# A change to a kernel

A Trainium2 kernel in Tile. Each change is traced through the code before it is run; then its result is given, and at the end why.

## The inputs

From the reference program:

~~~python
D_MODEL = 1024
BATCH = 1
SEQ = 512
DEPTH = 2
HEAD_DIM = 64
D_FF = 2816
ROPE_THETA = 10000.0
NORM_EPS = 1e-6
NEG_INF = -1e30
A_HEADS = 4
A_VDIM = 2 * HEAD_DIM
A_OUT = A_HEADS * A_VDIM
A_QBLOCK = 128
A_SIZES = (2 * A_HEADS * HEAD_DIM, 2 * A_HEADS * HEAD_DIM, A_OUT)
A_COLS = sum(A_SIZES)
B_HEADS = 8
B_DIM = B_HEADS * HEAD_DIM
B_W_RANK = 64
B_A_RANK = 64
B_G_RANK = 128
B_GN_EPS = 64e-5
B_SIZES = (B_DIM, B_DIM, B_DIM, B_W_RANK, B_A_RANK, B_G_RANK)
B_COLS = sum(B_SIZES)
AB_COLS = A_COLS + B_COLS
C_HEADS = 8
C_KV_GROUPS = 2
C_HPG = C_HEADS // C_KV_GROUPS
C_OUT = C_HEADS * HEAD_DIM
C_KVW = C_KV_GROUPS * HEAD_DIM
CMP_BLOCK = 32
CMP_STRIDE = 16
CMP_HIDDEN = 256
SLC_BLOCK = 64
N_SELECT = 16
WINDOW = 512
C_QBLOCK = 64
FORCE_BONUS = 1e4
C_SIZES = (C_OUT, C_KVW, C_KVW, C_KVW, C_KVW, C_KVW, C_KVW, 3 * C_HEADS)
C_COLS = sum(C_SIZES)
D_HEADS = 4
D_QK = 64
D_V = 128
D_OUT = D_HEADS * D_V
D_CHUNK = 64
D_CONV = 4
D_COLS = sum(D_SIZES)
~~~

The reference program's inputs, by name, type and shape:

~~~text
x: float32 [1, 512, 1024]
ffa_norm: float32 [2, 1024]
ffa_gate: float32 [2, 1024, 2816]
ffa_up: float32 [2, 1024, 2816]
ffa_down: float32 [2, 2816, 1024]
mix_norm: float32 [2, 1024]
ffb_norm: float32 [2, 1024]
ffb_gate: float32 [2, 1024, 2816]
ffb_up: float32 [2, 1024, 2816]
ffb_down: float32 [2, 2816, 1024]
ab_w_in: float32 [1, 1024, 3328]
ab_w_out: float32 [1, 1024, 1024]
diff_lam: float32 [1, 4, 64]
diff_subln: float32 [1, 128]
rwkv_mu: float32 [1, 1792]
rwkv_w0: float32 [1, 512]
rwkv_w2: float32 [1, 64, 512]
rwkv_a0: float32 [1, 512]
rwkv_a2: float32 [1, 64, 512]
rwkv_g2: float32 [1, 128, 512]
rwkv_kk: float32 [1, 512]
rwkv_ka: float32 [1, 512]
rwkv_rk: float32 [1, 8, 64]
rwkv_lnw: float32 [1, 512]
rwkv_lnb: float32 [1, 512]
cd_w_in: float32 [1, 1024, 2848]
cd_w_out: float32 [1, 1024, 1024]
nsa_pe_k: float32 [1, 32, 64]
nsa_w1_k: float32 [1, 2048, 256]
nsa_w2_k: float32 [1, 256, 64]
nsa_pe_v: float32 [1, 32, 64]
nsa_w1_v: float32 [1, 2048, 256]
nsa_w2_v: float32 [1, 256, 64]
mlstm_conv_w: float32 [1, 4, 512]
mlstm_conv_b: float32 [1, 512]
mlstm_ig_b: float32 [1, 4]
mlstm_fg_b: float32 [1, 4]
mlstm_norm: float32 [1, 512]
final_norm: float32 [1024]
~~~

## The kernel

This version passes the check below. Parts that the changes do not touch are left out, as marked.

~~~python
import math
from contextlib import ExitStack, contextmanager
import numpy as np
import concourse.bass as bass
import concourse.tile as tile
from concourse import mybir
F32 = mybir.dt.float32
FR = mybir.dt.float32r
BF = mybir.dt.bfloat16
AF = mybir.ActivationFunctionType
ALU = mybir.AluOpType
AX = mybir.AxisListType
P = 128
T = 512
NT = T // P
D = 1024
KD = D // P
DFF = 2816
NF = DFF // P
HF = NF // 2
EPS = 1e-6
NEG = -1e30
LC = 64
NCH = T // LC
EH = math.exp(-0.5)
N_CMP = 31
LEVELS = (2, 4, 8, 16)
def _rope(pos):
    inv = (10000.0 ** (-np.arange(0, 64, 2, dtype=np.float32) / 64)).astype(np.float32)
    ang = np.asarray(pos, np.float32)[:, None] * inv[None, :]
    ang = np.concatenate([ang, ang], axis=-1).astype(np.float32)
    sgn = np.concatenate([-np.ones(32, np.float32), np.ones(32, np.float32)])
    cos, sin = np.cos(ang).T, np.sin(ang).T
    return np.tile(cos, (2, 1)), np.tile(sin, (2, 1)), np.tile(sin * sgn[:, None], (2, 1))
def _pack(parts):
    cols, at = [], {}
    n = 0
    for name, a in parts:
        a = np.asarray(a, np.float32).reshape(P, -1)
        at[name] = (n, a.shape[1])
        n += a.shape[1]
        cols.append(a)
    return np.ascontiguousarray(np.concatenate(cols, axis=1)), at
def _constants():
    p = np.arange(P)
    c128 = np.arange(P)
    s, t = (p % LC)[:, None], np.arange(LC)[None, :]
    main = [
        ("ident", np.eye(P)),
        ("ones", np.ones((P, P))),
        ("causal", np.where(c128[None, :] <= p[:, None], 0.0, NEG)),
        ("causal_t", np.where(p[:, None] <= c128[None, :], 0.0, NEG)),
    ]
    cos, sin, sins = _rope(np.arange(T))
    rope = [("cos", cos), ("sin", sins)]
    rwkv = [
# ... lines 57 to 61 left out
        ("reset", np.tile((np.arange(T) % LC != 0), (P, 1))),
# ... lines 63 to 73 left out
    ]
    return {"main": _pack(main), "rope": _pack(rope), "rwkv": _pack(rwkv), "nsa": _pack(nsa)}
CONST = _constants()
HALF = (slice(0, 64), slice(64, 128))
LAM0 = 0.8 - 0.6 * math.exp(-0.3 * 0)
H64 = lambda ap: ap.rearrange("p (c t) -> p c t", t=LC)
BUFS = {
# ... lines 81 to 88 left out
AHEAD = {"inv": 500, "chain": 1000}
# ... lines 90 to 97 left out
class Trunk:
    def __init__(self, ctx, tc, a):
        self.tc, self.nc, self.a = tc, tc.nc, a
        nc = self.nc
        pool = lambda name, bufs, **kw: ctx.enter_context(tc.tile_pool(name=name, bufs=bufs, **kw))
        self.cp = pool("cp", 1)
        self.xp = pool("xp", KD)
        self.xwp = pool("xwp", KD)
        self.raw = pool("raw", BUFS["raw"])
        self.wsp = pool("wsp", BUFS["wsp"])
        self.tmp = pool("tmp", BUFS["tmp"])
        self.ps = None
        self.x, self.vecs = [None] * KD, {}
        self.xw = [None] * KD
        self.rstd = None
        self.table, self.looked_up = None, []
        arr, at = CONST["main"]
        main = self.cp.tile([P, arr.shape[1]], F32, name="c_main")
        self.main = lambda name: main[:, at[name][0]:at[name][0] + P]
        self.ident, self.ones, self.causal_t = self.main("ident"), self.main("ones"), self.main("causal_t")
        self.load_main = lambda c0, c1: nc.sync.dma_start(main[:, c0:c1], a["c_main"][:, c0:c1])
        self.eps = self.cp.tile([P, 1], F32, name="eps")
        nc.vector.memset(self.eps, EPS)
        self.identb = self.cp.tile([P, P], BF, name="identb")
        self.causal = self.cp.tile([P, 2 * P], BF, name="causal")
    @contextmanager
    def phase(self, name, **banks):
        with self.tc.tile_pool(name=name, bufs=1, reuse_waits="tile") as pool, \
                self.tc.tile_pool(name=name + "_ps", bufs=1, space=bass.MemoryType.PSUM, reuse_waits="tile") as ps:
            self.pool, self.ps, self.banks = pool, ps, banks
            yield pool
    def psum(self, tag="mm"):
        return self.ps.tile([P, T], F32, name="ps", tag="ps_" + tag, bufs=self.banks[tag])
    def temp(self):
        return self.tmp.tile([P, T], F32, name="t", tag="t")
    def tile(self, name, shape=(P, T), dt=F32):
        return self.pool.tile(list(shape), dt, name=name, bufs=BUFS.get(name, 1))
    def behind(self, ins, before):
        for b in before:
            self.tc.add_manual_dep(ins.ins, b.ins.name, mybir.DependencyInfo(
                mybir.DependencyClass.NoSync, mybir.DependencyReason.DATA), reason="table")
        return ins
    def act(self, *args, **kw):
        ins = self.nc.scalar.activation(*args, **kw)
        if self.table is not None:
            self.behind(ins, [self.table])
        self.looked_up.append(ins)
    def use_table(self, name):
        load = self.nc.scalar.preload_act_table_set(name)
        self.table = self.behind(load, self.looked_up)
        self.looked_up = []
    def log_exp_table(self):
        self.use_table("natural_log_exp_and_others")
    def load_const(self, pool, name):
        arr, at = CONST[name]
        t = pool.tile([P, arr.shape[1]], F32, name=f"c_{name}")
        self.nc.sync.dma_start(t, self.a[f"c_{name}"])
        return {k: t[:, o:o + n] for k, (o, n) in at.items()}, at
    def load_vectors(self, rows, dma):
        nc = self.nc
        total = sum(n for _, _, n in rows)
        vr = self.temp()[:, :P]
        n0 = 0
        for name, src, n in rows:
            dma(vr[n0:n0 + n, :], src)
            n0 += n
        p = self.psum()
        nc.tensor.transpose(p[:, :total], vr[:total, :], self.ident[:total, :total])
        vecs = self.cp.tile([P, total], F32, name="vecs_" + rows[0][0])
        nc.vector.tensor_copy(vecs, p[:, :total])
        n0 = 0
        for name, _, n in rows:
            self.vecs[name] = vecs[:, n0:n0 + n]
            n0 += n
    def late_vectors(self):
        a = self.a
        self.load_vectors([
            ("mix", a["mix_norm"].rearrange("l (r p) -> (l r) p", p=P), 16),
            ("ffb", a["ffb_norm"].rearrange("l (r p) -> (l r) p", p=P), 16),
            ("subln", a["diff_subln"], 1),
            ("mu", a["rwkv_mu"][0].rearrange("(r p) -> r p", p=P), 14),
            ("w0", a["rwkv_w0"][0].rearrange("(r p) -> r p", p=P), 4),
            ("a0", a["rwkv_a0"][0].rearrange("(r p) -> r p", p=P), 4),
            ("kk", a["rwkv_kk"][0].rearrange("(r p) -> r p", p=P), 4),
            ("ka", a["rwkv_ka"][0].rearrange("(r p) -> r p", p=P), 4),
            ("rk", a["rwkv_rk"][0].rearrange("(r h) p -> r (h p)", h=2), 4),
            ("lnw", a["rwkv_lnw"][0].rearrange("(r p) -> r p", p=P), 4),
            ("lnb", a["rwkv_lnb"][0].rearrange("(r p) -> r p", p=P), 4),
            ("cw", a["mlstm_conv_w"][0].rearrange("j (r p) -> (j r) p", p=P), 16),
            ("cb", a["mlstm_conv_b"][0].rearrange("(r p) -> r p", p=P), 4),
            ("mn", a["mlstm_norm"][0].rearrange("(r p) -> r p", p=P), 4),
        ], self.nc.gpsimd.dma_start)
    def vec(self, name, i):
        return self.vecs[name][:, i:i + 1]
    def mm3(self, out, w, x, start, stop):
        mm = self.nc.tensor.matmul
        mm(out, w[0], x[0], start=start, stop=False)
        mm(out, w[0], x[1], start=False, stop=False)
        mm(out, w[1], x[0], start=False, stop=stop)
    def weights(self, srcs, shape):
        nc = self.nc
        n = shape[0] * shape[1]
        view = lambda t: t[:, :n].rearrange("p (k c) -> p k c", k=shape[0])
        raw = self.raw.tile([P, D], F32, name="wraw")
        if sum(src.shape[-1] for _, src in srcs) < shape[1]:
            nc.gpsimd.memset(raw, 0.0)
        for c, src in srcs:
            nc.sync.dma_start(view(raw)[:, :, c:c + src.shape[-1]], src)
        hi = self.wsp.tile([P, D], FR, name="whi")
        lo = self.wsp.tile([P, D], FR, name="wlo")
        nc.scalar.activation(hi[:, :n], raw[:, :n], AF.Copy)
        nc.vector.tensor_sub(lo[:, :n], raw[:, :n], hi[:, :n].bitcast(F32))
        return view(hi), view(lo)
    def column_weights(self, w, *cols):
        if len(cols) == 1 and isinstance(cols[0], int):
            cols = ((0, cols[0], P),)
        return self.weights([(o, w[:, c:c + n].rearrange("(k p) c -> p k c", p=P)) for o, c, n in cols], (KD, P))
    def split_x(self, src, k, scale=None):
        nc = self.nc
        hi = self.xwp.tile([P, T], FR, name="xhi", tag="xhi")
        lo = self.xwp.tile([P, T], FR, name="xlo", tag="xlo")
        if scale is None:
            nc.scalar.activation(hi, src, AF.Copy)
            nc.vector.tensor_sub(lo, src, hi.bitcast(F32))
        else:
            nc.scalar.activation(hi, src, AF.Copy, scale=scale)
            nc.vector.scalar_tensor_tensor(lo, src, scale, hi.bitcast(F32), op0=ALU.mult, op1=ALU.subtract)
        return hi, lo
    def set_x(self, k, xt, norm=None):
        nc = self.nc
        self.x[k] = xt
        if norm is not None:
            self.xw[k] = self.split_x(xt, k, norm(k))
        sq = self.temp()
        nc.scalar.activation(sq, xt, AF.Square)
        if k == 0:
            self.acc = sq
        else:
            nc.vector.tensor_add(self.acc, self.acc, sq)
        if k == KD - 1 and norm is not None:
            p = self.psum()
            nc.tensor.matmul(p, self.ones, self.acc, start=True, stop=True)
            self.set_rstd(p)
    def set_rstd(self, p):
        nc = self.nc
        s = self.temp()
        self.act(s, p, AF.Sqrt, bias=self.eps, scale=1.0 / D)
        self.rstd = self.cp.tile([P, T], F32, name="rstd")
        nc.vector.reciprocal(self.rstd, s)
    def load_x(self, norm):
        nc, a = self.nc, self.a
        with self.phase("start", mm=8):
            self.load_main(0, P)
            xs = [self.tile("xi", (P, D)) for t in range(NT)]
            nc.sync.dma_start(xs[0], a["x"][0, :P, :])
            self.load_vectors([("ffa", a["ffa_norm"].rearrange("l (r p) -> (l r) p", p=P), 16)], nc.sync.dma_start)
            for t in range(1, NT):
                nc.sync.dma_start(xs[t], a["x"][0, t * P:(t + 1) * P, :])
            for k in range(KD):
                p = self.psum()
                for t in range(NT):
                    nc.tensor.transpose(p[:, t * P:(t + 1) * P], xs[t][:, k * P:(k + 1) * P], self.ident)
                self.x[k] = self.xp.tile([P, T], F32, name="x")
                nc.vector.tensor_copy(self.x[k], p)
                self.xw[k] = self.split_x(self.x[k], k, norm(k))
            self.load_main(P, 4 * P)
            nc.vector.tensor_copy(self.identb, self.ident)
            nc.vector.memset(self.causal[:, :P], 0.0)
            nc.vector.tensor_copy(self.causal[:, P:], self.main("causal"))
            p = self.psum()
            for k in range(KD):
                sq = self.temp()
                nc.scalar.activation(sq, self.x[k], AF.Square)
                nc.tensor.matmul(p, self.ones, sq, start=k == 0, stop=k == KD - 1)
            self.set_rstd(p)
    def ffn(self, wg, wu, wd, norm):
        nc = self.nc
        with self.phase("ffn", mm=8):
            if "mix" not in self.vecs:
                self.late_vectors()
            for half in range(2):
                hs = []
                for i in range(HF):
                    ft = half * HF + i
                    ws = [self.column_weights(w, ft * P) for w in (wg, wu)]
                    pg, pu = self.psum(), self.psum()
                    cut = KD - 1 if ft == 0 else KD
                    for k0, k1 in ((0, cut), (cut, KD)):
                        for p, w in zip((pg, pu), ws):
                            for k in range(k0, k1):
                                self.mm3(p, (w[0][:, k], w[1][:, k]), self.xw[k], k == 0, k == KD - 1)
                    g = self.tile("g")
                    nc.vector.tensor_mul(g, pg, self.rstd)
                    self.act(g, g, AF.Silu)
                    u = self.tile("u")
                    nc.vector.tensor_mul(u, pu, self.rstd)
                    nc.vector.tensor_mul(u, u, g)
                    hi, lo = self.tile("hhi", dt=FR), self.tile("hlo", dt=FR)
                    nc.scalar.activation(hi, u, AF.Copy)
                    nc.vector.tensor_sub(lo, u, hi.bitcast(F32))
                    hs.append((hi, lo))
                for dp in range(0, KD, 2):
                    pd = [self.psum(), self.psum()]
                    for i0 in range(0, HF, 4):
                        n = min(4, HF - i0)
                        r0 = (half * HF + i0) * P
                        w = self.weights([(0, wd[r0:r0 + n * P, dp * P:dp * P + 256].rearrange(
                            "(k p) c -> p k c", p=P))], (n, 256))
                        for j, p in enumerate(pd):
                            for i in range(n):
                                self.mm3(p, (w[0][:, i, j * P:j * P + P], w[1][:, i, j * P:j * P + P]), hs[i0 + i],
                                         i0 + i == 0, i0 + i == HF - 1)
                    for j, p in enumerate(pd):
                        x = self.x[dp + j]
                        nc.vector.scalar_tensor_tensor(x, p, 0.5, x, op0=ALU.mult, op1=ALU.add)
                        if half:
                            self.set_x(dp + j, x, norm)
    def project(self, *cols):
        w = self.column_weights(self.w_in, *cols)
        p = self.psum("mm")
        for k in range(KD):
            self.mm3(p, (w[0][:, k], w[1][:, k]), self.xw[k], k == 0, k == KD - 1)
        return p
    def scaled(self, name, *cols, scale=None):
        p = self.project(*cols)
        t = self.tile(name) if name else self.temp()
        if scale is None:
            self.nc.vector.tensor_mul(t, p, self.rstd)
        else:
            self.nc.vector.scalar_tensor_tensor(t, p, scale, self.rstd, op0=ALU.mult, op1=ALU.mult)
        return t
    def out_project(self, w, rows, outs, last, norm):
        nc = self.nc
        os_, ws = [], []
        ohi = self.wsp.tile([P, D], FR, name="whi")
        olo = self.wsp.tile([P, D], FR, name="wlo")
        for i, (r, o) in enumerate(zip(rows, outs)):
            hi, lo = ohi[:, i * T:(i + 1) * T], olo[:, i * T:(i + 1) * T]
            nc.scalar.activation(hi, o, AF.Copy)
            nc.vector.tensor_sub(lo, o, hi.bitcast(F32))
            os_.append((hi, lo))
            ws.append(self.weights([(0, w[r * P:(r + 1) * P, :].rearrange("p (k c) -> p k c", k=KD))], (KD, P)))
        for d in range(KD):
            p = self.psum("mm")
            for i, (ow, w_) in enumerate(zip(os_, ws)):
                self.mm3(p, (w_[0][:, d], w_[1][:, d]), ow, i == 0, i == len(rows) - 1)
            x = self.x[d]
            nc.vector.tensor_add(x, x, p)
            if last:
                self.set_x(d, x, norm)
    def rope(self, t, out_name, temp):
        nc = self.nc
        sw = self.tile(temp) if temp else self.temp()
        for b in range(4):
            nc.sync.dma_start(sw[b * 32:b * 32 + 32, :], t[(b ^ 1) * 32:(b ^ 1) * 32 + 32, :])
        out = self.tile(out_name)
        nc.vector.tensor_mul(sw, sw, self.trig["sin"])
        nc.vector.tensor_mul(out, t, self.trig["cos"])
        nc.vector.tensor_add(out, out, sw)
        return out
    def to_tokens(self, t, out, stream, rows=P):
        nc = self.nc
        p = self.psum(stream)
        for i in range(NT):
            nc.tensor.transpose(p[:, i * rows:(i + 1) * rows], t[:rows, i * P:(i + 1) * P], self.ident[:rows, :rows])
        nc.scalar.activation(out, p[:, :NT * rows].rearrange("p (a b) -> p a b", b=rows), AF.Copy)
        return out
    def to_columns(self, toks, stream):
        p = self.psum(stream)
        for i, t in enumerate(toks):
            self.nc.tensor.transpose(p[:, i * P:(i + 1) * P], t, self.ident)
        return p
    def softmax_rows(self, qs, k, i, z):
        nc = self.nc
        n, G = (i + 1) * P, len(qs)
        s = self.psum("s")
        if i < 2:
            nc.tensor.matmul(s[:, :G * n], self.identb, self.causal[:, None, 2 * P - n:].to_broadcast([P, G, n]),
                             start=True, stop=False)
            for j, q in enumerate(qs):
                nc.tensor.matmul(s[:, j * n:(j + 1) * n], q[:, i * P:n], k[:, :n], start=False, stop=j == G - 1)
        else:
            nc.tensor.matmul(s[:, :n], qs[0][:, i * P:n], k[:, :n], start=True, stop=False)
            nc.tensor.matmul(s[:, i * P:n], self.identb, self.causal[:, P:], start=False, stop=True)
        m = self.tile("sm_m", (P, 4))
        nc.vector.tensor_reduce(m[:, :G], s[:, :G * n].rearrange("p (h t) -> p h t", t=n), AX.X, ALU.max, negate=True)
        e = self.tile("sm_e")
        for j in range(G):
            self.act(e[:, j * n:(j + 1) * n], s[:, j * n:(j + 1) * n], AF.Exp, bias=m[:, j:j + 1], accum_out=z[:, j:j + 1])
        return e
    def transpose_rows(self, e, n, stream):
        nc = self.nc
        p = self.psum(stream)
        for j in range(n):
            nc.tensor.transpose(p[:, j * P:(j + 1) * P], e[:, j * P:(j + 1) * P], self.ident)
        t = self.tile("smT", (P, NT, P))
        nc.vector.tensor_copy(t[:, :n, :].rearrange("p a b -> p (a b)"), p[:, :n * P])
        return t
    def mix0(self, norm):
        a = self.a
        self.w_in, w_out = a["ab_w_in"][0], a["ab_w_out"][0]
        with self.phase("m0", **BANKS0):
            self.k0, _ = self.load_const(self.pool, "rwkv")
            self.trig, _ = self.load_const(self.pool, "rope")
            R, Dh, ob, oa = {}, {}, {}, {}
            self.diff_lambda()
            low = self.rwkv_low()
            for step, i in ORDER0:
                if step == "in":
                    R[i] = self.rwkv_in(i)
                elif step == "prep":
                    for _ in self.rwkv_prep(i, R[i], low):
                        pass
                elif step == "inv":
                    more = self.rwkv_prep(i + 1, R[i + 1], low) if i < 3 else iter(())
                    with self.tc.high_priority(AHEAD["inv"]):
                        for _ in self.rwkv_inverse(R[i]):
                            next(more, None)
                        for _ in more:
                            pass
                elif step == "chain":
                    with self.tc.high_priority(AHEAD["chain"]):
# ... lines 420 to 424 left out
                else:
                    self.out_project(w_out, (i, 4 + i), (oa[i], ob[i]), i == 3, norm)
    def shifted(self, c0, row, name):
        nc = self.nc
        p = self.project(c0)
        pr = self.tile("pr", (P, T + 1))
        nc.vector.memset(pr[:, 0:1], 0.0)
        nc.vector.tensor_mul(pr[:, 1:], p, self.rstd)
        t = self.temp()
        nc.scalar.activation(t, pr[:, :T], AF.Copy, scale=self.vec("mu", row))
        out = self.tile(name)
        nc.vector.scalar_tensor_tensor(out, pr[:, 1:], self.mu1[:, row:row + 1], t, op0=ALU.mult, op1=ALU.add)
        return out
    def rwkv_low(self):
        nc = self.nc
        self.mu1 = self.tile("mu1", (P, 14))
        nc.vector.tensor_scalar(self.mu1, self.vecs["mu"], -1.0, 1.0, op0=ALU.mult, op1=ALU.add)
        self.gneps = self.tile("gneps", (P, 2))
        nc.vector.memset(self.gneps[:, 0:1], 64e-5)
        nc.vector.memset(self.gneps[:, 1:2], 1e-12)
        wa = self.shifted(6 * T, 12, "wa")
        gl = self.shifted(6 * T + P, 13, "gl")
        self.act(wa[:64, :], wa[:64, :], AF.Tanh)
        self.act(gl, gl, AF.Sigmoid)
        return wa, gl
    def rwkv_in(self, hp):
        return {"in": [self.shifted((3 + i) * T + hp * P, 4 * i + hp, "rkv") for i in range(3)]}
    def rwkv_prep(self, hp, R, low):
        nc = self.nc
        mm = nc.tensor.matmul
        K0 = self.k0
        wa, gl = low
        cs = slice(hp * P, (hp + 1) * P)
        r, k, v = R["in"]
        wag = R["wag"] = self.tile("wag", (P, 2, P))
# ... lines 460 to 462 left out
        p = self.psum("pi")
        mm(p, wag[:64, 0, :], wa[:64, :], start=True, stop=True)
        sig = self.tile("tr")
        self.act(sig, p, AF.Sigmoid, bias=self.vec("w0", hp))
        p = self.psum("pi")
        mm(p, wag[64:, 0, :], wa[64:, :], start=True, stop=True)
        av = self.tile("tr")
        self.act(av, p, AF.Sigmoid, bias=self.vec("a0", hp))
        yield
        self.log_exp_table()
        s = self.tile("tr")
        nc.vector.tensor_tensor_scan(s, K0["reset"], sig, 0.0, ALU.mult, ALU.add)
        end = H64(s)[:, :, LC - 1:LC]
        pc = R["pc"] = self.tile("pc", (P, NCH))
        self.act(pc, end.rearrange("p c o -> p (c o)"), AF.Exp, scale=-EH)
        d = self.tile("tr")
        nc.vector.tensor_sub(H64(d), H64(s), end.to_broadcast([P, NCH, LC]))
        AR = R["AR"] = self.tile("AR", (P, NCH, P))
        BK = R["BK"] = self.tile("BK", (P, NCH, P))
        e = self.tile("tr")
# ... lines 483 to 487 left out
        sq = self.tile("tr")
        nc.scalar.activation(sq, k, AF.Square, scale=self.vec("kk", hp))
        p = self.psum("pi")
        mm(p, K0["blk"], sq, start=True, stop=True)
        yield
        self.act(sq, p, AF.Ln, bias=self.gneps[:, 1:2])
        self.act(sq, sq, AF.Exp, scale=-0.5)
        nc.vector.scalar_tensor_tensor(sq, k, self.vec("kk", hp), sq, op0=ALU.mult, op1=ALU.mult)
        nc.vector.scalar_tensor_tensor(AR[:, :, :LC], H64(sq), -1.0, H64(sig), op0=ALU.mult, op1=ALU.mult)
        nc.vector.tensor_mul(sq, sq, av)
        for j, h in enumerate(HALF):
            nc.vector.tensor_mul(BK[h, :, 64 * j:64 * j + 64], H64(sq)[h], H64(d)[h])
        nc.vector.tensor_scalar(av, av, 1.0, self.vec("ka", hp), op0=ALU.subtract, op1=ALU.mult)
        nc.vector.scalar_tensor_tensor(k, av, 1.0, k, op0=ALU.add, op1=ALU.mult)
# ... lines 502 to 505 left out
        p = self.psum("pi")
        mm(p, K0["blk"], r, start=True, stop=True)
        bonus = R["bonus"] = self.tile("bonus")
        nc.vector.tensor_mul(bonus, p, v)
    def rwkv_inverse(self, R):
        nc = self.nc
        mm = nc.tensor.matmul
        K0 = self.k0
        AR, BK = R["AR"], R["BK"]
# ... lines 515 to 518 left out
        for j, h in enumerate(HALF):
            Sa.append(self.tile(f"Sa{j}", square))
            Sr.append(self.tile(f"Sr{j}", square))
            for q in range(2):
                p = self.psum("pi")
                for c in range(4):
                    mm(p[:, c * P:(c + 1) * P], BK[h, 4 * q + c, :], AR[h, 4 * q + c, :], start=True, stop=True)
                for i, t in enumerate((Sa[j], Sr[j])):
                    nc.vector.tensor_mul(t[:, 4 * q:4 * q + 4, :],
                                         p.rearrange("p (c x) -> p c x", x=P)[:, :, i * LC:(i + 1) * LC],
                                         K0["score"][:, i * LC:(i + 1) * LC][:, None, :].to_broadcast([P, 4, LC]))
        A, X, Y = [self.tile(n, square) for n in "AXY"]
# ... lines 531 to 535 left out
        def products(lhs, rhs):
            p = self.psum("pi")
            for c in range(NCH):
                for h in HALF:
                    mm(p[h, c * LC:(c + 1) * LC], lhs[h, c, :], rhs[h, c, :], start=True, stop=True)
            return H64(p)
        for li in range(len(LEVELS)):
            yield
            p = products(A, X)
            W = self.tile("W", square)
            nc.vector.tensor_mul(W, p, bc(K0["lev"][:, li * LC:(li + 1) * LC]))
            p = products(Y, W)
            X2, Y2 = self.tile("X", square), self.tile("Y", square)
            nc.vector.tensor_add(X2, X, p)
            nc.vector.transpose(flat(Y2), flat(X2))
            X, Y = X2, Y2
# ... lines 552 to 554 left out
        Q = self.tile("Q", (P, NCH, 32))
        p = self.psum("pi")
        for c in range(NCH):
            for j in range(2):
                mm(p[hi[j], c * 32:(c + 1) * 32], Sa[j][lo[j], c, 32:], Y[lo[j], c, :32], start=True, stop=True)
        nc.vector.tensor_copy(Q[hi[0]], half(p, hi[0]))
        nc.scalar.activation(Q[hi[1]], half(p, hi[1]), AF.Copy)
        p = self.psum("pi")
        for c in range(NCH):
            for j in range(2):
                mm(p[lo[j], c * 32:(c + 1) * 32], Q[hi[j], c, :], X[hi[j], c, 32:], start=True, stop=True)
        nc.vector.tensor_copy(X[lo[0], :, 32:], half(p, lo[0]))
        nc.scalar.activation(X[lo[1], :, 32:], half(p, lo[1]), AF.Copy)
        R["X"] = X
    def rwkv_chain(self, hp, R, low):
        nc = self.nc
        mm = nc.tensor.matmul
        K0 = self.k0
        wa, gl = low
        AR, BK, Sa, Sr, X, pc = R["AR"], R["BK"], R["Sa"], R["Sr"], R["X"], R["pc"]
        v = R["in"][2]
        BT = self.tile("BT", (P, NCH, P))
        for q in range(2):
            p = self.psum("pc")
            for c in range(4):
                nc.tensor.transpose(p[:, c * P:(c + 1) * P], BK[:, 4 * q + c, :], self.ident)
            nc.scalar.activation(BT[:, 4 * q:4 * q + 4, :].rearrange("p c x -> p (c x)"), p, AF.Copy)
        UV = self.tile("UV", (P, NCH, P))
        vs = self.tile("tg").rearrange("p (m o t) -> p m o t", o=2, t=LC)
        v4 = v.rearrange("p (m o t) -> p m o t", o=2, t=LC)
        for o_ in range(2):
            nc.scalar.activation(vs[:, :, o_, :], v4[:, :, 1 - o_, :], AF.Copy)
        for w_, src in ((0, v), (1, vs.rearrange("p m o t -> p (m o t)"))):
            p = self.psum("pc")
            for m in range(4):
                nc.tensor.transpose(p[:, m * P:(m + 1) * P], src[:, m * P:(m + 1) * P], self.ident)
            p4 = p.rearrange("p (m x) -> p m x", x=P)
            UVm = UV.rearrange("p (m o) x -> p m o x", o=2)
            nc.vector.tensor_copy(UVm[64:, :, 1 - w_, :64], p4[64:, :, :64])
            nc.scalar.activation(UVm[:64, :, w_, 64:], p4[:64, :, 64:], AF.Copy)
        p = self.psum("pc")
        for c in range(NCH):
            for j, h in enumerate(HALF):
                kr = HALF[1 - j]
                mm(p[h, c * LC:(c + 1) * LC], Sa[j][kr, c, :], UV[kr, c, 64 * j:64 * j + 64], start=True, stop=True)
        BV = self.tile("BV")
        nc.scalar.activation(BV, p, AF.Copy)
        py = self.psum("py")
        S = S2 = None
        for c in range(NCH):
            w1 = BV[:, c * LC:(c + 1) * LC]
            if S is not None:
                pw = self.psum("pc")
                for j, h in enumerate(HALF):
                    mm(pw[h, :64], AR[h, c, :LC], S[h, :], start=True, stop=True)
                w2 = self.tile("w1", (P, LC))
                nc.vector.tensor_add(w2, pw[:, :64], w1)
                w1 = w2
            pu = self.psum("pc")
            for j, h in enumerate(HALF):
                mm(pu[h, :64], X[h, c, :], w1[h, :], start=True, stop=True)
            nc.vector.tensor_copy(UV[:64, c, :64], pu[:64, :64])
            nc.scalar.activation(UV[64:, c, 64:], pu[64:, :64], AF.Copy)
            if c < NCH - 1:
                ps = self.psum("pc")
                for j, h in enumerate(HALF):
                    mm(ps[h, :64], BT[:, c, 64 * j:64 * j + 64], UV[:, c, 64 * j:64 * j + 64], start=True, stop=True)
                S2 = self.tile("S", (P, LC))
                decay = pc[:, c + 1:c + 2]
                if S is None:
                    nc.vector.tensor_scalar(S2, ps[:, :64], decay, None, op0=ALU.mult)
                else:
                    sd = self.tile("Sq", (P, LC))
                    nc.scalar.activation(sd, S, AF.Copy, scale=decay)
                    nc.vector.scalar_tensor_tensor(S2, ps[:, :64], decay, sd, op0=ALU.mult, op1=ALU.add)
            for j, h in enumerate(HALF):
                mm(py[h, c * LC:(c + 1) * LC], UV[:, c, 64 * j:64 * j + 64], Sr[j][:, c, :], start=True, stop=S is None)
                if S is not None:
                    mm(py[h, c * LC:(c + 1) * LC], S[h, :], AR[h, c, LC:], start=False, stop=True)
            S = S2
        y, q = self.tile("tg"), self.tile("tg")
        nc.scalar.activation(y, py, AF.Copy)
        p = self.psum("pc")
        mm(p, K0["blk"], y, start=True, stop=True)
        nc.vector.scalar_tensor_tensor(y, p, -1.0 / 64, y, op0=ALU.mult, op1=ALU.add)
        nc.scalar.activation(q, y, AF.Square)
        p = self.psum("pc")
        mm(p, K0["blk"], q, start=True, stop=True)
        self.act(q, p, AF.Ln, bias=self.gneps[:, 0:1], scale=1.0 / 64)
        self.act(q, q, AF.Exp, scale=-0.5)
        nc.vector.scalar_tensor_tensor(y, y, self.vec("lnw", hp), q, op0=ALU.mult, op1=ALU.mult)
        nc.vector.scalar_tensor_tensor(y, y, self.vec("lnb", hp), R["bonus"], op0=ALU.add, op1=ALU.add)
        p = self.psum("pc")
        mm(p, R["wag"][:, 1, :], gl, start=True, stop=True)
        out = self.tile("ob")
        nc.vector.tensor_mul(out, p, y)
        return out
    def diff_lambda(self):
        nc, a = self.nc, self.a
        lm = self.temp()[:, :256].rearrange("p (j d) -> p j d", d=64)
        nc.sync.dma_start(lm, a["diff_lam"].rearrange("o j d -> o (j d)").to_broadcast([P, 256]).rearrange(
            "p (j d) -> p j d", d=64))
        ls = self.tile("ls", (P, 2))
# ... lines 658 to 660 left out
        self.nlam = self.tile("nlam", (P, 1))
        nc.vector.tensor_sub(self.nlam, ls[:, 1:2], ls[:, 0:1])
        nc.vector.tensor_scalar(self.nlam, self.nlam, -LAM0, None, op0=ALU.add)
        self.sub8 = self.tile("sub8", (P, 1))
        nc.vector.tensor_scalar(self.sub8, self.vec("subln", 0), 1.0 - LAM0, None, op0=ALU.mult)
    def diff_in(self, h):
        q = self.rope(self.scaled(None, h * P, scale=0.125), "qk", None)
        k = self.rope(self.scaled(None, T + h * P), "qk", None)
        v = self.to_tokens(self.scaled(None, 2 * T + h * P), self.tile("vtok", (P, NT, P)), "s")
        return q, k, v
    def diff_attend(self, q, k, v):
        nc = self.nc
        mm = nc.tensor.matmul
        on = self.tile("on", (P, NT, P))
        for i in range(NT):
            n = (i + 1) * P
            z = self.tile("z", (P, 2))
# ... lines 678 to 687 left out
            ss = self.tile("ss", (P, 1))
            junk = self.tile("junk", (P, P))
            nc.scalar.activation(junk, po[:, :P], AF.Square, accum_out=ss)
            self.act(ss, ss, AF.Ln, bias=self.eps, scale=1.0 / P)
            self.act(ss, ss, AF.Exp, scale=-0.5)
            nc.vector.tensor_scalar(on[:, i, :], po[:, :P], ss, None, op0=ALU.mult)
        p = self.to_columns([on[:, i, :] for i in range(NT)], "s")
        out = self.tile("oa")
        nc.vector.tensor_scalar(out, p, self.sub8, None, op0=ALU.mult)
        return out
    def mix1(self, norm):
        a = self.a
        self.w_in, w_out = a["cd_w_in"][0], a["cd_w_out"][0]
        with self.phase("m1", **BANKS1):
# ... lines 702 to 704 left out
            for step, i in ORDER1:
# ... lines 706 to 710 left out
                elif step == "v":
                    N["v", i] = self.to_tokens(self.scaled(None, (896, 1152)[i]), self.tile("nv", (P, NT, P)), "t")
# ... lines 713 to 738 left out
                elif step == "outm":
                    self.out_project(w_out, (4 + i, 5 + i), (om[i], om[i + 1]), False, norm)
                else:
                    self.out_project(w_out, (i, i + 1), (self.nsa_columns(N["on"], k) for k in (i, i + 1)), i == 2, norm)
    def mix1_gates(self):
        nc, a = self.nc, self.a
        g = self.scaled(None, (0, 1280, 24), (32, 2328, 4), (64, 2332, 4))
        bias = self.tile("gbias", (P, 1))
# ... lines 747 to 749 left out
        gt = self.to_tokens(g, self.tile("gt", (P, NT, 24)), "s", rows=24)
        li, lf = self.temp()[:4, :], self.temp()[:4, :]
        y, b = self.tile("pm")[:4, :], self.tile("dm")[:4, :]
        m = self.tile("fm", (4, T))
# ... lines 754 to 765 left out
        ccol = self.to_tokens(li, self.tile("ccol", (P, NT, 4)), "s", rows=4)
        mcol = self.to_tokens(b, self.tile("mcol", (P, NT, 4)), "s", rows=4)
        self.act(mcol, mcol, AF.Exp, scale=-1.0)
        return gt, m, ccol, mcol
    def mlstm_in(self, i):
        nc = self.nc
        p = self.project(1304 + i * P)
        pr = self.tile("cpr", (P, T + 3))
        nc.vector.memset(pr[:, :3], 0.0)
        nc.vector.tensor_mul(pr[:, 3:], p, self.rstd)
        t = self.tile("mqk")
        nc.scalar.activation(t, pr[:, :T], AF.Identity, scale=self.vec("cw", i), bias=self.vec("cb", i))
        for j in range(1, 4):
            nc.vector.scalar_tensor_tensor(t, pr[:, j:j + T], self.vec("cw", 4 * j + i), t, op0=ALU.mult, op1=ALU.add)
        return t
    def mlstm_values(self, h):
        v = self.scaled(None, 1816 + h * P)
        vt = self.tile("mvt", (P, NT, P + 1))
        self.nc.vector.memset(vt[:, :, P:], 1.0)
        self.to_tokens(v, vt[:, :, :P], "ms")
        return vt
    def mlstm_head(self, h, gates, qk, vt, og):
        nc = self.nc
        mm = nc.tensor.matmul
        _, m, ccol, mcol = gates
        rows = HALF[h % 2]
        q, k = qk[h // 2][rows], qk[2 + h // 2][rows]
        p = self.psum("ms")
        mm(p, self.ident[:4, h:h + 1].to_broadcast([4, P]), m, start=True, stop=True)
        pm = self.tile("pm")
        nc.scalar.activation(pm, p, AF.Copy)
        dm = self.tile("dm")
        nc.vector.tensor_sub(dm.rearrange("p (a b) -> p a b", b=P), pm.rearrange("p (a b) -> p a b", b=P),
                             self.causal_t[:, None, :].to_broadcast([P, NT, P]))
        ws = []
        for r in range(NT):
            s0 = r * P
            w = self.tile("mw")
# ... lines 804 to 807 left out
            p = self.psum("ms")
            mm(p[:, s0:], k[:, s0:s0 + P], q[:, s0:], start=True, stop=True)
            nc.vector.scalar_tensor_tensor(w[:, s0:], p[:, s0:], 0.125, w[:, s0:], op0=ALU.mult, op1=ALU.mult)
            ws.append(w)
        hn = self.tile("hn", (P, NT, P))
        z = self.tile("mz", (P, 2, NT))
        for s in range(NT):
# ... lines 815 to 822 left out
            junk = self.tile("junk", (P, P))
            nc.scalar.activation(junk, hn[:, s, :], AF.Square, accum_out=z[:, 1, s:s + 1])
        self.act(z[:, 1, :], z[:, 1, :], AF.Ln, bias=self.eps, scale=1.0 / P)
        self.act(z[:, 1, :], z[:, 1, :], AF.Exp, scale=-0.5)
        nc.vector.tensor_mul(hn, hn, z[:, 1, :][:, :, None].to_broadcast([P, NT, P]))
        p = self.to_columns([hn[:, s, :] for s in range(NT)], "ms")
        out = self.tile("om")
        nc.vector.scalar_tensor_tensor(out, p, self.vec("mn", h), og, op0=ALU.mult, op1=ALU.mult)
        return out
    def compress(self, zt, side):
        nc, a = self.nc, self.a
        z2 = self.tile("z2", (P, 2, T))
        nc.scalar.activation(z2[:64, 0, :], zt[:64, :], AF.Copy)
        nc.sync.dma_start(z2[64:, 0, :T - 1], zt[:64, 1:])
        nc.sync.dma_start(z2[:64, 1, :], zt[64:, :])
        nc.scalar.activation(z2[64:, 1, :T - 1], zt[64:, 1:], AF.Copy)
        pe = self.tile("pe", (P, 16))
        pr = self.tile("pe_raw", (16, P))
        nc.sync.dma_start(pr, a[f"nsa_pe_{side}"][0].rearrange("(m o) d -> m (o d)", o=2))
        p = self.psum("ms")
        nc.tensor.transpose(p[:, :16], pr, self.ident[:16, :16])
        nc.vector.tensor_copy(pe, p[:, :16])
        zs = self.tile("zs", (P, 16, 2, N_CMP))
# ... lines 846 to 849 left out
        for m0 in range(0, 16, 2):
            w = self.tile("cw1", (P, 2, 2 * P))
            nc.sync.dma_start(w, w1[:, m0:m0 + 2, :])
            for m in range(2):
                nc.tensor.matmul(ph[:2 * N_CMP, :2 * P], zs[:, m0 + m].rearrange("p g n -> p (g n)"), w[:, m, :],
                                 start=m0 + m == 0, stop=m0 + m == 15)
        hx, hr = [self.tile(n, (2 * N_CMP, 2 * P)) for n in ("hx", "hr")]
        nc.scalar.activation(hx, ph[:2 * N_CMP, :2 * P], AF.Copy)
        nc.scalar.activation(hr, ph[:2 * N_CMP, :2 * P], AF.Square)
        nc.vector.tensor_scalar(hr, hr, 0.044715, 1.0, op0=ALU.mult, op1=ALU.add)
        nc.vector.tensor_mul(hr, hr, hx)
# ... lines 861 to 866 left out
        for i in range(2):
            nc.tensor.transpose(p[:, i * 64:i * 64 + 2 * N_CMP], hr[:, i * P:(i + 1) * P], self.ident[:2 * N_CMP, :2 * N_CMP])
        hid = self.tile("hid", (P, 2, 2 * N_CMP))
        nc.vector.tensor_copy(hid, p[:, :P].rearrange("p (i c) -> p i c", i=2)[:, :, :2 * N_CMP])
        return hid
    def nsa_compress(self, N):
        nc, a = self.nc, self.a
        mm = nc.tensor.matmul
        w2 = self.tile("w2", (P, 2, 3, 64))
        nc.sync.dma_start(w2[:, :, 0, :], a["nsa_w2_k"][0].rearrange("(i p) d -> p i d", p=P))
# ... lines 877 to 886 left out
        kcmp = self.tile("kcmp", (P, 2, N_CMP))
# ... lines 888 to 897 left out
        vcmp = self.tile("vcmp", (P, 2, 4, 64))
        nc.vector.memset(vcmp, 0.0)
        for h in range(4):
            r = slice(32 * h, 32 * h + N_CMP)
            nc.scalar.activation(vcmp[r, :, h, :], p[r, :P].rearrange("p (g e) -> p g e", g=2), AF.Copy)
        N["kcmp"], N["vcmp"] = kcmp, vcmp
    def nsa_selected(self, N, b, i):
        nc = self.nc
        mm = nc.tensor.matmul
        q, kk, vv = N["q"], N["k", b], N["v", b]
        gi = N["gates"][:, i, :].rearrange("p (h b) -> p h b", b=3)
        G = max(1, NT // (i + 1))
        z = self.tile("nz", (P, 8))
# ... lines 911 to 922 left out
        t = self.tile("no") if i in N["on"] else self.tile("non")
        nc.vector.tensor_mul(t.rearrange("p (h e) -> p h e", e=64), po.rearrange("p (h e) -> p h e", e=64),
                             z[:, :, None].to_broadcast([P, 8, 64]))
        on = N["on"].setdefault(i, t)
        if on is not t:
            nc.vector.tensor_add(on, on, t)
    def nsa_compressed(self, N, i):
        nc = self.nc
        mm = nc.tensor.matmul
        q, kcmp, vcmp, on = N["q"], N["kcmp"], N["vcmp"], N["on"][i]
        gi = N["gates"][:, i, :].rearrange("p (h b) -> p h b", b=3)
        cols = slice(i * P, (i + 1) * P)
        e = self.tile("ce", (P, 8, 32))
        ev = e[:, :, :N_CMP]
        bc = lambda t, n=8: t[:, i * 32:i * 32 + N_CMP][:, None, :].to_broadcast([P, n, N_CMP])
        for g in range(2):
            p = self.psum("s")
            p3 = p[:, :P].rearrange("p (h n) -> p h n", n=32)
            for h in range(4):
                mm(p3[:, h, :N_CMP], q[h][HALF[g], cols], kcmp[HALF[g], 0, :], start=True, stop=True)
            nc.vector.tensor_add(ev[:, 4 * g:4 * g + 4], p3[:, :, :N_CMP], bc(self.k1["cadd"], 4))
        st = self.tile("cst", (P, 2, 8))
# ... lines 945 to 954 left out
        for g in range(2):
            nc.tensor.transpose(p[:, g * P:(g + 1) * P], e[:, 4 * g:4 * g + 4, :].rearrange("p h n -> p (h n)"), self.ident)
        et = self.tile("cet", (P, 2, P))
        nc.scalar.activation(et.rearrange("p g q -> p (g q)"), p[:, :256], AF.Copy)
        po = self.psum("t")
        for g in range(2):
            mm(po[:, g * 256:(g + 1) * 256], et[:, g, :], vcmp[:, g].rearrange("p h e -> p (h e)"), start=True, stop=True)
        nc.vector.tensor_add(on, on, po)
    def nsa_columns(self, toks, k):
        p = self.to_columns([toks[i][:, k * P:(k + 1) * P] for i in range(NT)], "t")
        out = self.tile("oc")
        self.nc.scalar.activation(out, p, AF.Copy)
        return out
    def finish(self, out):
        nc, a = self.nc, self.a
        with self.phase("end", mm=8):
            w = self.tile("fw", (P, D))
            nc.sync.dma_start(w, a["final_norm"].rearrange("(o d) -> o d", o=1).to_broadcast([P, D]))
            xs = [self.tile("xi", (P, D)) for _ in range(NT)]
            for k in range(KD):
                p = self.psum()
                for t in range(NT):
                    nc.tensor.transpose(p[:, t * P:(t + 1) * P], self.x[k][:, t * P:(t + 1) * P], self.ident)
                for t in range(NT):
                    cols = slice(k * P, (k + 1) * P)
                    nc.vector.tensor_mul(xs[t][:, cols], p[:, t * P:(t + 1) * P], w[:, cols])
            p = self.psum()
            for t in range(NT):
                nc.tensor.matmul(p[:, t:t + 1], self.acc[:, t * P:(t + 1) * P], self.ones[:, :1], start=True, stop=True)
            r = self.tile("fr", (P, NT))
            self.act(r, p[:, :NT], AF.Sqrt, bias=self.eps, scale=1.0 / D)
            nc.vector.reciprocal(r, r)
            for t in range(NT):
                if t % 2:
                    nc.scalar.activation(xs[t], xs[t], AF.Copy, scale=r[:, t:t + 1])
                else:
                    nc.vector.tensor_scalar(xs[t], xs[t], r[:, t:t + 1], None, op0=ALU.mult)
                nc.sync.dma_start(out[0, t * P:(t + 1) * P, :], xs[t])
def tile_trunk(tc, a, out):
    with ExitStack() as ctx:
        tr = Trunk(ctx, tc, a)
        norm = lambda name, layer: (lambda k: tr.vec(name, KD * layer + k))
        tr.load_x(norm("ffa", 0))
        for layer in range(2):
            tr.ffn(a["ffa_gate"][layer], a["ffa_up"][layer], a["ffa_down"][layer], norm("mix", layer))
            (tr.mix0, tr.mix1)[layer](norm("ffb", layer))
            tr.ffn(a["ffb_gate"][layer], a["ffb_up"][layer], a["ffb_down"][layer], norm("ffa", 1) if layer == 0 else None)
        tr.finish(out)
_INS = ['x', 'ffa_norm', 'ffa_gate', 'ffa_up', 'ffa_down', 'mix_norm', 'ffb_norm', 'ffb_gate', 'ffb_up', 'ffb_down',
# ... lines 1004 to 1007 left out
_OUTS = [((1, 512, 1024), 'float32')]
def kernel(**inputs):
# ... lines 1010 to 1017 left out
    for name, a in given.items():
        arrays[f"in_{name}_dram"] = a
        aps[name] = nc.dram_tensor(f"in_{name}_dram", a.shape, _mybir.dt.from_np(a.dtype), kind="ExternalInput").ap()
    (shape, dtype), = _OUTS
    out = nc.dram_tensor("out_0_dram", shape, _mybir.dt.from_np(np.dtype(dtype)), kind="ExternalOutput").ap()
# ... lines 1023 to 1027 left out
~~~

## The check

Each version is built for the chip and then run in the instruction-level simulator with its race detector on. The run must end, and the outputs must be finite and agree with the reference within bounds. A version can fail by a data race, a semaphore race, a deadlock, NaN or inf, wrong values, a read of memory that it has not written, or a refusal by the build. The simulator fills memory that was never written with NaN and refuses most reads of bytes that still belong to an earlier tile. Tile gives a tile its slot at its first write; tiles of one tag take their slots in the order in which the code first writes them, while other ready work may be reordered; a deadlock over slots is found when the kernel is built.

## Change 1, to the kernel above

~~~diff
--- before.py
+++ after.py
@@ -228,18 +228,21 @@
         self.x[k] = xt
         if norm is not None:
             self.xw[k] = self.split_x(xt, k, norm(k))
+        self.add_square(k)
+        if k == KD - 1 and norm is not None:
+            self.set_rstd()
+    def add_square(self, k):
+        nc = self.nc
         sq = self.temp()
-        nc.scalar.activation(sq, xt, AF.Square)
+        nc.scalar.activation(sq, self.x[k], AF.Square)
         if k == 0:
             self.acc = sq
         else:
             nc.vector.tensor_add(self.acc, self.acc, sq)
-        if k == KD - 1 and norm is not None:
-            p = self.psum()
-            nc.tensor.matmul(p, self.ones, self.acc, start=True, stop=True)
-            self.set_rstd(p)
-    def set_rstd(self, p):
-        nc = self.nc
+    def set_rstd(self):
+        nc = self.nc
+        p = self.psum()
+        nc.tensor.matmul(p, self.ones, self.acc, start=True, stop=True)
         s = self.temp()
         self.act(s, p, AF.Sqrt, bias=self.eps, scale=1.0 / D)
         self.rstd = self.cp.tile([P, T], F32, name="rstd")
@@ -257,24 +260,22 @@
                 p = self.psum()
                 for t in range(NT):
                     nc.tensor.transpose(p[:, t * P:(t + 1) * P], xs[t][:, k * P:(k + 1) * P], self.ident)
+                self.xw[k] = self.split_x(p, k, norm(k))
                 self.x[k] = self.xp.tile([P, T], F32, name="x")
-                nc.vector.tensor_copy(self.x[k], p)
-                self.xw[k] = self.split_x(self.x[k], k, norm(k))
-            self.load_main(P, 4 * P)
-            nc.vector.tensor_copy(self.identb, self.ident)
-            nc.vector.memset(self.causal[:, :P], 0.0)
-            nc.vector.tensor_copy(self.causal[:, P:], self.main("causal"))
-            p = self.psum()
-            for k in range(KD):
-                sq = self.temp()
-                nc.scalar.activation(sq, self.x[k], AF.Square)
-                nc.tensor.matmul(p, self.ones, sq, start=k == 0, stop=k == KD - 1)
-            self.set_rstd(p)
+                nc.scalar.activation(self.x[k], p, AF.Copy)
+    def after_load(self):
+        nc = self.nc
+        for k in range(KD):
+            self.add_square(k)
+        self.set_rstd()
+        self.load_main(P, 4 * P)
+        nc.vector.tensor_copy(self.identb, self.ident)
+        nc.vector.memset(self.causal[:, :P], 0.0)
+        nc.vector.tensor_copy(self.causal[:, P:], self.main("causal"))
+        self.late_vectors()
     def ffn(self, wg, wu, wd, norm):
         nc = self.nc
         with self.phase("ffn", mm=8):
-            if "mix" not in self.vecs:
-                self.late_vectors()
             for half in range(2):
                 hs = []
                 for i in range(HF):
@@ -286,6 +287,8 @@
                         for p, w in zip((pg, pu), ws):
                             for k in range(k0, k1):
                                 self.mm3(p, (w[0][:, k], w[1][:, k]), self.xw[k], k == 0, k == KD - 1)
+                    if self.rstd is None:
+                        self.after_load()
                     g = self.tile("g")
                     nc.vector.tensor_mul(g, pg, self.rstd)
                     self.act(g, g, AF.Silu)
~~~

### Trace

1. The hunks, in order.
 - `set_x`: the square and accumulation move into `add_square(k)`. The matmul against `self.ones` moves into `set_rstd()`, which now takes no argument. Touched: tag `t` of `tmp`, one `mm` PSUM bank, `self.acc`.
 - `add_square`: reads `self.x[k]` instead of `xt`; `set_x` assigns `self.x[k] = xt` first.
 - `set_rstd`: takes a PSUM tile, multiplies `self.ones` by `self.acc`, then runs Sqrt and the reciprocal into `rstd` in `cp`.
 - `load_x`: `split_x` reads the PSUM tile `p`; `self.x[k]` is filled by a ScalarE copy instead of a VectorE one. The tail is removed: `load_main(P, 4 * P)`, `identb`, `causal`, the eight-matmul sum of squares, `set_rstd(p)`.
 - New `after_load`: eight `add_square` calls, `set_rstd()`, `load_main(P, 4 * P)`, `identb`, `causal`, `late_vectors()`.
 - `ffn`: the `late_vectors` guard is gone. After the gate and up matmuls comes `if self.rstd is None: self.after_load()`.

2. `set_x` and `add_square` in the later calls. For k = 0, `self.acc = sq`; for k = 1..7, `nc.vector.tensor_add(self.acc, self.acc, sq)`. At k = 7 with a norm, `set_rstd()` forms the total. The order of operations matches the old text, and `self.x[k] = xt` precedes the read. With `norm` None (the last FFN), `set_rstd` is not called and `finish` uses `self.acc`, as before. Nothing changes here.

3. `load_x`, new operands. `split_x(p, k, norm(k))` issues `nc.scalar.activation(hi, src, AF.Copy, scale=scale)` with `src` in PSUM, then `nc.vector.scalar_tensor_tensor(lo, src, scale, hi.bitcast(F32), ...)`.
 Is the VectorE instruction legal? The Trainium skill's PSUM page allows a VectorE instruction one tensor input from PSUM and does not count pointer scalars. Here `p` is the only PSUM tensor, `hi` is in SBUF, and `scale` is a `[P, 1]` SBUF column. All start at partition 0, so no quadrants differ.
 ScalarE may read PSUM as well, and both outputs go to SBUF. ScalarE and VectorE reading one bank at the same time would collide, but the VectorE instruction also needs `hi`, which ScalarE has to finish, and Tile serializes same-bank accesses by two engines. The later ScalarE read for `self.x[k]` falls under the same tracking. The values are the same fp32 numbers, since a copy changes none of them. Legal and ordered.

4. Vectors needed inside `load_x`. `norm("ffa", 0)` reads `self.vecs["ffa"]`, written by `load_vectors` before the loop. That transpose and the x transposes use `self.ident`, columns 0..127 of `main`, and `self.load_main(0, P)` loads exactly those. Covered.

5. PSUM and temp slots at the `after_load` call. The phase is `ffn` with `mm=8`. On the first trip, half = 0, i = 0, `pg` and `pu` hold two of the eight banks. `set_rstd` takes a third and `late_vectors` a fourth.
 Could the temp pool deadlock? `acc` keeps one slot for the whole sum. Each `sq` for k = 1..7 lives only until its add, so two slots suffice; `s` is first written after the matmul has read `acc`, and the matmul does not depend on `s`. `late_vectors` takes another after these can be released. `set_x` already held `acc` across seven squares and then `s` in the passing kernel, so the same number is live. `BUFS["tmp"]` itself is in a left-out line, but demand does not exceed that of `set_x`. No cycle appears.

6. Do the FFN matmuls need anything that `after_load` produces? They read `self.xw[k]`, written in `load_x`, and the weights. `g` uses `self.rstd` after the call, when it has been assigned. `self.rstd` starts as None in `__init__`, and `load_x` no longer sets it, so the branch is taken once, at ft = 0. On the second trip it is set and the branch is skipped. In `ffn`, `set_x` is reached at half = 1, where `norm("mix", 0)` looks up `vecs["mix"]`; `late_vectors` ran at half = 0. The lookup holds.

7. The constants in `main`. Its layout follows from `_constants`: `ident`, `ones`, `causal`, `causal_t`, each P wide, packed in that order. So `ident` is columns 0..127, `ones` 128..255, `causal` 256..383 and `causal_t` 384..511.
 Writers of `main`: only `load_main`, which is `nc.sync.dma_start(main[:, c0:c1], a["c_main"][:, c0:c1])`. It is called with `(0, P)` in `load_x` and with `(P, 4 * P)` in `after_load`.

8. Which comes first, the write or the read of columns 128..255? In the old `load_x`, `self.load_main(P, 4 * P)` stood before `nc.tensor.matmul(p, self.ones, sq, ...)`. In the new code:
 - `self.load_x(...)` writes columns 0..127 only.
 - `ffn` reaches `after_load`; the loop builds `self.acc`.
 - `self.set_rstd()` traces `nc.tensor.matmul(p, self.ones, self.acc, start=True, stop=True)`, reading columns 128..255.
 - Only then is `self.load_main(P, 4 * P)` traced.
 Could the DMA nevertheless run ahead of the matmul? Tile derives dependencies from the traced order. A read followed by a write of the same bytes is a write-after-read, so the DMA is made to wait for the matmul. No schedule lets the data arrive first.
 Does any other line write these bytes? `__init__` memsets only `self.eps`, and nothing else printed names `main` as a destination. The tile sits in `cp`, entered first in `__init__`, with no earlier tile there. The bytes are unwritten, filled with NaN by the simulator.

9. What follows from that read. The stationary operand of the first `set_rstd` is a 128 by 128 block of unwritten memory. If the read were let through, every element of `p` would be NaN, then `s`, then `rstd`, then `g` and `u`. The fault is met at the matmul itself, on the first trip of the first FFN, ahead of any output.

10. The rest of `after_load`. `identb` copies `self.ident`, already loaded. `self.causal[:, P:]` copies `self.main("causal")` after the DMA that fills columns 256..383, so this read is ordered properly. `causal_t` is used much later, in `mlstm_head`. The row loads of `late_vectors` go through `nc.gpsimd.dma_start` into a fresh temp, and its transpose uses `self.ident`. Only `ones` is on the wrong side of the load.

11. Weighing. The PSUM operands, the slots, the banks and the delayed `late_vectors` all close. The one fault, certain on every schedule, is that `set_rstd()` in `after_load` reads `self.ones` before `self.load_main(P, 4 * P)` writes it, and dependency tracking pins that order. The build has no evident reason to object, since the tile as a whole has a slot from its first write. The forecast is a failure in the simulator at that matmul, as a read of never-written memory; NaN spreading from the same read is the nearest alternative name.

Verdict before the run: it reads memory that it has not written, or goes out of bounds (chance of passing: 3 in 100).

### Result

The version read memory that it had not written, or went out of bounds.

~~~text
RuntimeError: Attempt to read data for sbuf tensor c_main_73 (id: 6) accessed memory that's uninitialized
~~~

## Trying a fix

Step 8 found this: `c_main_73` is the `main` tile, named `c_main`, and the uninitialized part is columns 128..255, the `ones` block that `set_rstd()` reads before `self.load_main(P, 4 * P)` writes it. The repair has to trace that load ahead of `self.set_rstd()` in `after_load`.

~~~diff
--- before.py
+++ after.py
@@ -266,8 +266,8 @@
     def after_load(self):
         nc = self.nc
+        self.load_main(P, 4 * P)
         for k in range(KD):
             self.add_square(k)
         self.set_rstd()
-        self.load_main(P, 4 * P)
         nc.vector.tensor_copy(self.identb, self.ident)
         nc.vector.memset(self.causal[:, :P], 0.0)
~~~

With the load traced first, the matmul on `self.ones` waits for the DMA that fills columns 128..511, so it reads written bytes. The load writes none of columns 0..127 and takes no new slot or bank. What remains is a second fault hidden by the first: the delayed `late_vectors`. It looked closed in the trace, so a pass is likely. Chance of passing: 90 in 100.

The patched version passed the check.

The pass confirms that the load's place in `after_load` was the fault and that the delayed `late_vectors` holds in the simulator; the patched version was not run on a chip. The patch cures the fault and keeps the change whole. The try's "the uninitialized part is columns 128..255" is too narrow: columns 128..511 were unwritten, and the matmul read 128..255. Directly before `self.set_rstd()` would also serve.

## Why change 1 failed

The deciding rule, that unwritten memory may as a rule not be read, comes from the check; the order comes from the code. Before the change, `self.load_main(P, 4 * P)` in `load_x` stood ahead of the matmul on `self.ones`, so the matmul waited for the DMA.

A chip would be harmed as well (not run): the matmul would use whatever SBUF held, giving a wrong `rstd`.

The trace in hindsight. Step 8 decided it, and step 7's column ranges recount correctly. Step 4 is right that `load_x` needs `ident` alone.

Step 8 is right in one more detail: "The tile sits in `cp`, entered first in `__init__`, with no earlier tile there." `cp` is the first pool, and `c_main` is its first `tile()` call; `nc.vector.memset(self.eps, EPS)` is traced before `load_main`, but `eps` is a tile of another tag. The finding does not depend on it.

Step 5 compares slot demand without the left-out `BUFS` values. The patched version's pass settles the questions of steps 3 and 5 for the build and the simulator.

To carry over. When a constant load is split or deferred and a computation moves into a helper with it, list the columns each helper call reads and check that the load of those columns is traced before the instruction that reads them, since a load traced afterwards is ordered behind the read.
